# A change to a kernel

A Trainium2 kernel in Tile. Each change is traced through the code before it is run; then its result is given, and at the end why.

## The inputs

From the reference program:

~~~python
D_MODEL = 1024
BATCH = 1
SEQ = 1024
DEPTH = 2
DEC_BATCH = 8
DEC_SEQ = 8
PAST_LEN = 512
PAGE_SIZE = 128
N_META = 16
N_A_LAYERS = DEPTH // 2
N_B_LAYERS = DEPTH - N_A_LAYERS
H_A = 8
DK_A = D_MODEL // (2 * H_A)
DV_A = D_MODEL // H_A
CHUNK_A = 64
GATE_CAP = 15.0
H_B = 16
DH_B = D_MODEL // H_B
Q_BLOCK = 128
D_FF = -(-8 * D_MODEL // (3 * 256)) * 256
EPS = 1e-6
kernel_name = 'fox_mlstm_yoco_step'
_drawn_inputs = setup_inputs
def setup_inputs(seed: int = 0) -> dict:
    key = jax.random.key(seed)
    ks = jax.random.split(key, 32)
    f32 = jnp.float32
    n_pages = PAST_LEN // PAGE_SIZE
    n_phys = (DEC_BATCH * n_pages * 5) // 4
    HK, HV, HD = H_A * DK_A, H_A * DV_A, H_B * DH_B
    def nrm(k, shape, scale=1.0):
        return jax.random.normal(k, shape, f32) * scale
    def gain(k, shape):
        return 1.0 + 0.05 * jax.random.normal(k, shape, f32)
    page_table = jax.random.permutation(ks[8], n_phys)[:DEC_BATCH * n_pages].reshape(DEC_BATCH, n_pages).astype(jnp.int32)
    return {
        'x_prompt': nrm(ks[0], (BATCH, SEQ, D_MODEL)),
        'x_sample': nrm(ks[1], (DEC_BATCH, DEC_SEQ, D_MODEL)),
        'state_C': nrm(ks[2], (N_A_LAYERS, DEC_BATCH, H_A, DK_A, DV_A), 0.5),
        'state_n': nrm(ks[3], (N_A_LAYERS, DEC_BATCH, H_A, DK_A), 0.5),
        'state_m': nrm(ks[4], (N_A_LAYERS, DEC_BATCH, H_A)),
        'cache_k': nrm(ks[5], (n_phys, PAGE_SIZE, H_B, DH_B)),
        'cache_v': nrm(ks[6], (n_phys, PAGE_SIZE, H_B, DH_B)),
        'cache_logf': jax.nn.log_sigmoid(3.0 + nrm(ks[7], (n_phys, PAGE_SIZE, H_B))),
        'page_table': page_table,
        'meta_tokens': nrm(ks[9], (N_META, D_MODEL)),
        'norm_a': gain(ks[10], (N_A_LAYERS, D_MODEL)),
        'w_in_a': nrm(ks[11], (N_A_LAYERS, D_MODEL, 2 * HK + 2 * HV + 2 * H_A), D_MODEL ** -0.5),
        'b_ig_a': nrm(ks[12], (N_A_LAYERS, H_A), 0.5),
        'b_fg_a': 3.0 + nrm(ks[13], (N_A_LAYERS, H_A), 0.5),
        'mh_norm_a': gain(ks[14], (N_A_LAYERS, H_A, DV_A)),
        'w_out_a': nrm(ks[15], (N_A_LAYERS, HV, D_MODEL), HV ** -0.5),
        'norm_kv': gain(ks[16], (D_MODEL,)),
        'w_kvf': nrm(ks[17], (D_MODEL, 2 * HD + H_B), D_MODEL ** -0.5),
        'b_fg_b': 3.0 + nrm(ks[18], (H_B,), 0.5),
        'k_norm_b': gain(ks[19], (DH_B,)),
        'norm_b': gain(ks[20], (N_B_LAYERS, D_MODEL)),
        'w_qo_b': nrm(ks[21], (N_B_LAYERS, D_MODEL, HD + D_MODEL), D_MODEL ** -0.5),
        'q_norm_b': gain(ks[22], (N_B_LAYERS, DH_B)),
        'w_out_b': nrm(ks[23], (N_B_LAYERS, HD, D_MODEL), HD ** -0.5),
        'norm_ffn': gain(ks[24], (DEPTH, D_MODEL)),
        'w_gate_up': nrm(ks[25], (DEPTH, D_MODEL, 2 * D_FF), D_MODEL ** -0.5),
        'w_down': nrm(ks[26], (DEPTH, D_FF, D_MODEL), D_FF ** -0.5),
        'norm_final': gain(ks[27], (D_MODEL,)),
    }
def setup_inputs(seed=0):
    import zlib
    import numpy as np
    out = dict(_drawn_inputs(seed))
    spreads = {}
    factors = {'cache_logf': 2.945, 'norm_b': 8.0, 'q_norm_b': 8.0}
    for name, (base, spread) in spreads.items():
        noise = np.random.default_rng([zlib.crc32(name.encode()), seed]).standard_normal(out[name].shape)
        drawn = base * np.exp(spread * noise) if base else spread * noise
        out[name] = __import__('jax').numpy.asarray(drawn.astype(out[name].dtype))
    for name, factor in factors.items():
        out[name] = (out[name] * factor).astype(out[name].dtype)
    return out
~~~

## The kernel

This version passes the check below. Parts that the changes do not touch are left out, as marked.

~~~python
from contextlib import ExitStack
import concourse.bass as bass
import concourse.tile as tile
from concourse import mybir
from concourse.masks import make_identity
F32 = mybir.dt.float32
F32R = mybir.dt.float32r
I32 = mybir.dt.int32
AF = mybir.ActivationFunctionType
ALU = mybir.AluOpType
AX = mybir.AxisListType
PSUM = bass.MemoryType.PSUM
DRAM = bass.MemoryType.DRAM
P = 128
D = 1024
KT = D // P
NB, NQ = 8, 8
NS = NB * NQ
NM = 16
SEQ = 1024
T0 = NS + NM
T = T0 + SEQ
NP = NM + SEQ
TT = [(0, T0)] + [(T0 + P * i, T0 + P * (i + 1)) for i in range(SEQ // P)]
NT = len(TT)
GRP = [(0, 1, 2), (3, 4, 5), (6, 7, 8)]
TS = [(TT[g[0]][0], TT[g[-1]][1]) for g in GRP]
SL = max(b - a for a, b in TS)
HA, DK, DV = 8, 64, 128
HB, DH = 16, 64
DFF = 2816
NF = DFF // P
PAGE, NPG = 128, 4
PAST = PAGE * NPG
EPS = 1e-6
CAP = 15.0
NEG = -1.0e30
G_A, G_F, G_KV, G_B, G_FIN, G_MH = 0, 8, 24, 32, 40, 48
NG = 56
class Net:
    def __init__(self, ctx, tc, I, O):
        self.ctx, self.tc, self.nc, self.I, self.O = ctx, tc, tc.nc, I, O
        self.n = 0
    def pool(self, name, bufs=1, **kw):
# ... lines 45 to 47 left out
    def uid(self, s):
        self.n += 1
        return f"{s}_{self.n}"
    def mm3(self, ps, sh, sl, mh, ml, first, last):
        mm = self.nc.tensor.matmul
        mm(ps, sh, mh, start=first, stop=False)
        mm(ps, sh, ml, start=False, stop=False)
        mm(ps, sl, mh, start=False, stop=last)
    def consts(self):
        nc, I = self.nc, self.I
        c = self.ctx.enter_context(self.pool("const"))
        self.dram = self.ctx.enter_context(self.tc.tile_pool(name="scr", bufs=1, space=DRAM))
        self.c = c
        self.ident = c.tile([P, P], F32, name="ident")
# ... lines 62 to 67 left out
        self.cqP = c.tile([P, 8, HB], F32, name="cqP")
# ... lines 69 to 84 left out
    def load_w(self, pieces, g=None, nk=KT):
# ... lines 86 to 97 left out
        hi = self.wp.tile([P, nk, n], F32R, name=self.uid("whi"), tag="whi", bufs=self.wbufs[1])
        lo = self.wp.tile([P, nk, n], F32R, name=self.uid("wlo"), tag="wlo", bufs=self.wbufs[1])
        self.split(raw, hi, lo)
        return hi, lo
    def split(self, src, hi, lo):
        self.nc.scalar.copy(hi, src)
        self.nc.vector.tensor_tensor(out=lo, in0=src, in1=hi.bitcast(F32), op=ALU.subtract)
# ... lines 105 to 122 left out
        self.X[t] = tuple(
            self.xp.tile([P, KT, n], F32R, name=self.uid(f"x{t}{s}"), tag=f"x{t}{s}") for s in "hl"
        )
# ... lines 126 to 130 left out
        xh, xl = self.X[t]
        return xh[:, k, a:b], xl[:, k, a:b]
    def fm_cols(self, ps, wh, wl, t):
        xh, xl = self.X[t]
# ... lines 135 to 142 left out
        for i, (t0, t1) in enumerate(TT):
# ... lines 144 to 152 left out
        t0, t1 = TS[t]
# ... lines 154 to 163 left out
                s = sp.tile([P, SL], F32, name=self.uid("ns"), tag="ns")[:, :n]
# ... lines 165 to 168 left out
        ps = pp.tile([P, 512], F32, name=self.uid("nps"), tag="n", bufs=1)
# ... lines 170 to 182 left out
        xh, xl = self.new_x(t)
# ... lines 184 to 197 left out
        for t0, t1 in TS:
# ... lines 199 to 201 left out
        nc, tc, I, O, ctx = self.nc, self.tc, self.I, self.O, self.ctx
        self.consts()
        self.hD = self.dram.tile([P, KT, T], F32, name="hD")
        self.X = {}
# ... lines 206 to 251 left out
    nc, I = self.nc, self.I
# ... lines 253 to 255 left out
        for i, (t0, t1) in enumerate(TT):
# ... lines 257 to 290 left out
    nc, I, O = self.nc, self.I, self.O
# ... lines 292 to 341 left out
def cache_prep(self):
    nc, I = self.nc, self.I
# ... lines 344 to 346 left out
    with self.pool("cp") as sp, self.pool("cpp", space=PSUM) as pp:
# ... lines 348 to 354 left out
        cs = sp.tile([P, PAST], F32, name="cs")
        lt = sp.tile([P, PAST], F32, name="csl")
        on = sp.tile([P, PAST], F32, name="cso")
        ps = pp.tile([P, 512], F32, name="csps")
        for n in range(NPG):
            nc.tensor.transpose(ps[:, n * P : n * P + P], lp[:, n].rearrange("p b h -> p (b h)"), self.ident)
        nc.scalar.activation(lt, ps, AF.Copy, scale=-1.0)
# ... lines 362 to 367 left out
def recurrence(self, kp, v, gates, qkD):
    nc, I, O = self.nc, self.I, self.O
    tm, den, ssq = self.fin
    if True:
        bias = kp.tile([P, 16], F32, name="gbias")
        nc.scalar.dma_start(bias[:, :8], I["b_ig_a"][0].partition_broadcast(P))
        nc.scalar.dma_start(bias[:, 8:], I["b_fg_a"][0].partition_broadcast(P))
        m0 = kp.tile([HA, NB], F32, name="m0")
# ... lines 376 to 378 left out
        for j in range(4):
            for a in range(2):
                nc.gpsimd.affine_select(out=selP[:, j, a * 64 : a * 64 + 64], in_=selP[:, j, a * 64 : a * 64 + 64],
                                        compare_op=ALU.not_equal, fill=1.0, base=-(2 * j + a), pattern=[[0, 64]],
                                        channel_multiplier=1)
        selS = kp.tile([NS, 4, P], F32, name="selS")
        nc.gpsimd.memset(selS, 0.0)
        for j in range(4):
            for a in range(2):
                nc.gpsimd.affine_select(out=selS[:, j, a * 64 : a * 64 + 64], in_=selS[:, j, a * 64 : a * 64 + 64],
                                        compare_op=ALU.not_equal, fill=1.0, base=-((2 * j + a) * 8 + 7),
                                        pattern=[[0, 64]], channel_multiplier=1)
        cap = kp.tile([P, P], F32, name="cap")
        nc.gpsimd.memset(cap, 0.0)
        nc.gpsimd.affine_select(out=cap, in_=cap, compare_op=ALU.is_ge, fill=NEG, base=0, pattern=[[1, P]],
                                channel_multiplier=-1)
        cap0 = kp.tile([T0, T0], F32, name="cap0")
        nc.gpsimd.memset(cap0, 0.0)
        nc.gpsimd.affine_select(out=cap0, in_=cap0, compare_op=ALU.is_ge, fill=NEG, base=0, pattern=[[1, T0]],
                                channel_multiplier=-1)
        c4 = cap0[:, :NS].rearrange("p (b t) -> p b t", t=NQ)
        nc.gpsimd.affine_select(out=c4, in_=c4, compare_op=ALU.is_ge, fill=NEG, base=0, pattern=[[-8, 8], [0, 8]],
                                channel_multiplier=1)
        nc.gpsimd.affine_select(out=cap0[:, NS:], in_=cap0[:, NS:], compare_op=ALU.is_ge, fill=NEG, base=-NS,
                                pattern=[[0, NM]], channel_multiplier=1)
        bm = kp.tile([NS, NB], F32, name="bm")
        nc.gpsimd.memset(bm, 1.0)
        nc.gpsimd.affine_select(out=bm, in_=bm, compare_op=ALU.is_ge, fill=0.0, base=0, pattern=[[-8, 8]],
                                channel_multiplier=1)
        nc.gpsimd.affine_select(out=bm, in_=bm, compare_op=ALU.is_ge, fill=0.0, base=7, pattern=[[8, 8]],
                                channel_multiplier=-1)
# ... lines 410 to 413 left out
        with self.pool("rowsA") as rp, self.pool("rowsAp", bufs=2, space=PSUM) as pp:
# ... lines 415 to 421 left out
            for dst, src in ((li, gates[:, :, :8]), (lf, lf_)):
                for q in range(3):
                    ps = pp.tile([HA, 512], F32, name=self.uid("rps"), tag="r")
                    i0 = (0, 3, 6)[q]
                    base = TT[i0][0]
# ... lines 427 to 452 left out
            sm = lambda a: a[:, :NS].rearrange("p (c t) -> p c t", t=NQ)
# ... lines 454 to 500 left out
def chunk(self, i, rp, pp, kp, C, v, qkD, eD, wD, tm, mask, wcP, den, ssq, sp=None, wcS=None, bm=None):
    nc, I, O = self.nc, self.I, self.O
    t0, t1 = TT[i]
    L = t1 - t0
# ... lines 505 to 520 left out
        ps = pp.tile([P, 512], F32, name="n0p", tag="sps", bufs=2)
# ... lines 522 to 527 left out
    at = eb
# ... lines 529 to 558 left out
        ps = pp.tile([P, DV + 1], F32, name=f"cp{i}{j}", tag="cps")
# ... lines 560 to 570 left out
        ps = pp.tile([P, 2, DV + 1], F32, name=f"nps{i}{g}", tag="nps", bufs=3)
# ... lines 572 to 618 left out
        ps = pp.tile([P, P], F32, name="nnp", tag="cps")
# ... lines 620 to 626 left out
def norm_heads(self, t, v, rp):
# ... lines 628 to 637 left out
    nc.scalar.activation(f, f, AF.Sqrt, scale=1.0 / DV, bias=self.eps)
    nc.vector.reciprocal(f, f)
    nc.vector.tensor_tensor(out=f, in0=f, in1=rd, op=ALU.mult)
    for x, i in enumerate(GRP[t]):
        L = TT[i][1] - TT[i][0]
# ... lines 643 to 645 left out
def gate_heads(self, v, ogD):
    nc = self.nc
    with self.pool("gh", bufs=3) as gp, self.pool("ghp", bufs=3, space=PSUM) as pp:
        for t, grp in enumerate(GRP):
            yh, yl = self.new_x(t)
            g0, g1 = TS[t]
            n = g1 - g0
            for h in range(HA):
                og = gp.tile([P, SL], F32, name=self.uid("ogc"), tag="ogc", bufs=4)
# ... lines 655 to 665 left out
def ffn(self, H, l, after):
    nc, I = self.nc, self.I
    wg, wd = I["w_gate_up"][l], I["w_down"][l]
    CH = 2
    with self.pool(f"ffn{l}", bufs=2) as fp, self.pool(f"ffnp{l}", bufs=3, space=PSUM) as pp:
        acts = {}
        def gate_up(f):
            ah = fp.tile([P, T], F32R, name=f"ah{l}_{f}", tag="ah", bufs=4)
            al = fp.tile([P, T], F32R, name=f"al{l}_{f}", tag="al", bufs=4)
            ss = []
            for u in range(2):
                c0 = u * DFF + f * P
# ... lines 678 to 691 left out
        def down(c, after=None):
# ... lines 693 to 718 left out
def final(self, H, t, gr, sp, pp):
    nc, O = self.nc, self.O
    for i in GRP[t]:
        t0, t1 = TT[i]
        L = t1 - t0
        o = sp.tile([P, D], F32, name=self.uid("of"), tag="nq", bufs=2)
        ps = pp.tile([P, 2, 512], F32, name=self.uid("fin"), tag="n", bufs=1)
        r = sp.tile([P, 3], F32, name=self.uid("fr"), tag="fr", bufs=2)
        for g in range(2):
            for k in range(4):
                nc.tensor.transpose(ps[:L, g, k * P : k * P + P], H[:, 4 * g + k, t0:t1], self.ident)
        for g in range(2):
            nc.scalar.activation(o[:L, g * 512 : g * 512 + 512], ps[:L, g], AF.Square, accum_out=r[:L, g : g + 1])
        nc.vector.tensor_tensor(out=r[:L, 2:3], in0=r[:L, 0:1], in1=r[:L, 1:2], op=ALU.add)
        nc.scalar.activation(r[:L, 2:3], r[:L, 2:3], AF.Sqrt, scale=1.0 / D, bias=self.eps[:L])
        nc.vector.reciprocal(r[:L, 2:3], r[:L, 2:3])
        for g in range(2):
            gs = slice(g * 512, g * 512 + 512)
            nc.vector.scalar_tensor_tensor(out=o[:L, gs], in0=ps[:L, g], scalar=r[:L, 2:3], in1=gr[:L, gs],
                                           op0=ALU.mult, op1=ALU.mult)
        if i == 0:
            nc.sync.dma_start(O["y_sample"].rearrange("b t d -> (b t) d"), o[:NS])
        else:
            nc.sync.dma_start(O["y_prompt"][0, (i - 1) * P : i * P], o)
@_add(Net)
def phase_b(self, ys):
# ... lines 745 to 761 stand in the diff
            nc.gpsimd.dma_start(so[:, cs], t[:NS, 0, :])
            nc.gpsimd.dma_start(po[:NM, cs], t[NS:T0, 0, :])
            nc.gpsimd.dma_start(po[NM:, cs].rearrange("(i p) d -> p i d", p=P), t[:, 1:, :])
        flat = lambda a: a.rearrange("t h d -> t (h d)")
        for c in (3, 0, 1, 2):
            vs = fp.tile([P, NT, 256], F32, name=f"vst{c}", tag="vst", bufs=1)
            def evac(i, m, ps):
                nc.scalar.copy(vs[:m, i, :], ps[:m, :256])
                if c == 3:
                    nc.scalar.copy(lf[:m, i, :], ps[:m, 256:272])
# ... lines 772 to 783 stand in the diff
                ss = fp.tile([P, NT, 4], F32, name=self.uid("ss"), tag="ss")
                nc.gpsimd.memset(ss, 1.0)
                def evac(i, m, ps):
                    nc.scalar.copy(raw[:m, i, :], ps[:m, :256])
                    sq = fp.tile([P, 256], F32, name=self.uid("sqb"), tag="sqb")
                    nc.scalar.activation(sq[:m], ps[:m, :256], AF.Square)
                    nc.vector.tensor_reduce(out=ss[:m, i, :], in_=sq[:m].rearrange("p (h d) -> p h d", d=DH),
                                            op=ALU.add, axis=AX.X)
# ... lines 792 to 813 stand in the diff
    with ExitStack() as cw, self.pool("spp") as sp, self.pool("sp2", bufs=2) as s2, self.pool("gb", bufs=3) as fp, \
            self.pool("spps", bufs=2, space=PSUM) as pp:
        self.wpools(cw, 2, 3)
        self.attend_sample(sp, s2, pp, *self.sample_prep(sp), ys)
        for m in range(8):
            wh, wl = self.load_w([wqo[:, D + m * P : D + (m + 1) * P]], G_B)
            for t, (t0, t1) in enumerate(TS):
                ps = pp.tile([P, 512], F32, name=self.uid("bps"), tag="b", bufs=3)
                self.fm_cols(ps[:, : t1 - t0], wh, wl, t)
                s = fp.tile([P, SL], F32, name=self.uid("ogb"), tag="ogb")
                nc.scalar.activation(s[:, : t1 - t0], ps[:, : t1 - t0], AF.Sigmoid)
                nc.gpsimd.dma_start(self.og2D[m, :, t0:t1], s[:, : t1 - t0])
@_add(Net)
def forget(self, lf):
    nc, I, O = self.nc, self.I, self.O
    with self.pool("fg") as fp, self.pool("fgp", bufs=1, space=PSUM) as pp:
        bf = fp.tile([P, HB], F32, name="bf")
        nc.scalar.dma_start(bf, I["b_fg_b"].partition_broadcast(P))
        nc.vector.tensor_tensor(out=lf, in0=lf, in1=bf.unsqueeze(1).broadcast_to([P, NT, HB]), op=ALU.add)
        self.log_sigmoid(fp, lf, [P, NT, HB], "B")
        nc.gpsimd.dma_start(O["s_logf"].rearrange("b t h -> (b t) h"), lf[:NS, 0, :])
        nc.gpsimd.dma_start(self.lfD, lf[:NS, 0, :])
        nc.gpsimd.dma_start(O["p_logf"][0, :NM], lf[NS:T0, 0, :])
        nc.gpsimd.dma_start(O["p_logf"][0, NM:].rearrange("(i p) h -> p i h", p=P), lf[:, 1:, :])
        lt = fp.tile([HB, T], F32, name="ltB")
        for q in range(3):
            ps = pp.tile([HB, 512], F32, name=f"fgps{q}", tag="fg")
            g0, g1 = TS[q]
# ... lines 842 to 845 left out
        on = fp.tile([HB, NP], F32, name="onB")
# ... lines 847 to 850 left out
        ps = pp.tile([P, 8, HB], F32, name="fgcq", tag="fg")
# ... lines 852 to 855 left out
def softmax_rows(self, pool, s, n, mx, cq, tag, bufs=3):
    nc = self.nc
    L = s.shape[0]
    nb = pool.tile([P, 3], F32, name=self.uid("nb"), tag=f"nb{tag}", bufs=bufs)[:L]
    nc.vector.scalar_tensor_tensor(out=nb[:, 0:1], in0=mx, scalar=cq, in1=cq, op0=ALU.subtract, op1=ALU.subtract,
                                   reverse0=True)
    nc.scalar.activation(s[:, :n], s[:, :n], AF.Exp, bias=nb[:, 0:1], accum_out=nb[:, 1:2])
    nc.vector.reciprocal(nb[:, 2:3], nb[:, 1:2])
    nc.gpsimd.tensor_tensor(out=s[:, :n], in0=s[:, :n], in1=nb[:, 2:3].broadcast_to([L, n]), op=ALU.mult)
@_add(Net)
def sample_prep(self, sp):
    nc, I, O = self.nc, self.I, self.O
# ... lines 868 to 871 left out
    on = sp.tile([P, NQ], F32, name="cson")
# ... lines 873 to 880 left out
    cq = sp.tile([P, NB], F32, name="cqS")
# ... lines 882 to 891 left out
    return cq, ncn
@_add(Net)
def row_mask(self, tmp, out, n):
    nc = self.nc
    for h in range(P // n):
        x = tmp[:, h, :]
        nc.gpsimd.memset(x, 0.0)
        nc.gpsimd.affine_select(out=x, in_=x, compare_op=ALU.is_ge, fill=NEG, base=-n * h, pattern=[[-1, n]],
                                channel_multiplier=1)
        nc.gpsimd.affine_select(out=x, in_=x, compare_op=ALU.is_ge, fill=NEG, base=n * h + n - 1, pattern=[[0, n]],
                                channel_multiplier=-1)
    nc.vector.tensor_reduce(out=out, in_=tmp.rearrange("p h t -> p t h"), op=ALU.max, axis=AX.X)
@_add(Net)
def attend_sample(self, sp, s2, pp, cq, ncn, Y):
    nc, I, O = self.nc, self.I, self.O
    NK = PAST + NS
    dm = sp.tile([P, 4, DH], F32, name="dm")
    nc.gpsimd.memset(dm, 1.0)
    for c in range(4):
        x = dm[32 * c : 32 * c + 32]
        nc.gpsimd.affine_select(out=x, in_=x, compare_op=ALU.is_ge, fill=0.0, base=0, pattern=[[-8, 4], [0, DH]],
                                channel_multiplier=1)
        nc.gpsimd.affine_select(out=x, in_=x, compare_op=ALU.is_ge, fill=0.0, base=7, pattern=[[8, 4], [0, DH]],
# ... lines 915 to 929 stand in the diff
        for z in range(2):
            r = slice(z * 64, z * 64 + 64)
            for u in range(2):
                c = (2 * u + z) * NQ
                nc.vector.tensor_copy(Q[r, u::2, c : c + NQ], qt[r, u::2, bs])
        ps = pp.tile([P, PAST], F32, name=f"sps{b}", tag="s", bufs=1)
        vb = []
        for n in range(NPG):
            pg = self.pages[b * NPG + n]
            kp = s2.tile([P, D], F32, name=f"kp{b}{n}", tag="kp", bufs=3)
            nc.sync.dma_start(kp, I["cache_k"][bass.DynSlice(pg, 1)].rearrange("a p h d -> (a p) (h d)"))
            vp = s2.tile([P, D], F32, name=f"vp{b}{n}", tag="vp", bufs=5)
            nc.sync.dma_start(vp, I["cache_v"][bass.DynSlice(pg, 1)].rearrange("a p h d -> (a p) (h d)"))
            vb.append(vp)
            kT = s2.tile([P, 8, PAGE], F32, name=f"kT{b}{n}", tag="kT")
            for g in range(2):
                pk = pp.tile([P, 4, P], F32, name=f"ktp{b}{n}{g}", tag="kt")
                for j in range(4):
                    nc.tensor.transpose(pk[:, j, :], kp[:, (4 * g + j) * P : (4 * g + j + 1) * P], self.ident)
                (nc.scalar.copy if g else nc.vector.tensor_copy)(kT[:, 4 * g : 4 * g + 4, :], pk)
# ... lines 950 to 961 left out
        mx = s2.tile([P, 2], F32, name=f"mx{b}", tag="mx")
        nc.vector.tensor_tensor_reduce(out=s[:, :PAST], in0=ps, in1=nck, scale=1.0, scalar=NEG, op0=ALU.add,
                                       op1=ALU.max, accum_out=mx[:, 0:1])
        nc.vector.tensor_tensor_reduce(out=s[:, PAST:], in0=pn[:, :NS], in1=ncn[:, b, :], scale=1.0,
                                       scalar=mx[:, 0:1], op0=ALU.add, op1=ALU.max, accum_out=mx[:, 1:2])
        self.softmax_rows(s2, s, NK, mx[:, 1:2], cq[:, b : b + 1], "S", 2)
        pt = s2.tile([P, 5, P], F32, name=f"ptS{b}", tag="ptS", bufs=1)
        ps = pp.tile([P, 4, P], F32, name=f"ptp{b}", tag="kt")
        for n in range(NPG):
            nc.tensor.transpose(ps[:, n, :], s[:, n * P : n * P + P], self.ident)
        nc.vector.tensor_copy(pt[:, :4, :], ps)
        nc.tensor.transpose(pn[:NS, 64 : 64 + P], s[:, PAST:], self.ident)
        nc.vector.tensor_copy(pt[:NS, 4, :], pn[:NS, 64 : 64 + P])
        po = pp.tile([P, 512], F32, name=f"po{b}", tag="po", bufs=1)
        for n in range(NPG + 1):
            for c in range(4):
                src, m = (vb[n], P) if n < NPG else (vn, NS)
                nc.tensor.matmul(po[32 * c : 32 * c + 32, :256], pt[:m, n, 32 * c : 32 * c + 32],
                                 src[:, 256 * c : 256 * c + 256], start=(n == 0), stop=(n == NPG))
        od = s2.tile([P, 4, DH], F32, name=f"od{b}", tag="od", bufs=1)
        nc.vector.tensor_tensor(out=od, in0=po[:, :256].rearrange("p (x d) -> p x d", x=4), in1=dm, op=ALU.mult)
        o1 = s2.tile([P, DH], F32, name=f"o1{b}", tag="o1", bufs=1)
        nc.vector.tensor_reduce(out=o1, in_=od.rearrange("p x d -> p d x"), op=ALU.add, axis=AX.X)
        nc.tensor.transpose(po[:DH, 256 : 256 + P], o1, self.ident)
        ov = po[:DH, 256 : 256 + P].rearrange("d (j z q) -> d j z q", z=2, q=NQ)
# ... lines 987 to 993 stand in the diff
    for g in range(2):
        nm = sp.tile([P, NM], F32, name=f"nm{g}")
        cm = sp.tile([P, 1], F32, name=f"cm{g}")
        for h in range(8):
            hh = 8 * g + h
            nc.sync.dma_start(nm[h * NM : (h + 1) * NM], self.cD[hh, :NM].partition_broadcast(NM))
            nc.sync.dma_start(cm[h * NM : (h + 1) * NM], self.cD[hh, :NM].unsqueeze(1))
        nc.vector.tensor_tensor(out=nm, in0=nm, in1=m16, op=ALU.add)
        Q = sp.tile([P, 4, P], F32, name=f"qmt{g}", tag="qmt")
        nc.gpsimd.memset(Q, 0.0)
        for j in range(4):
            for z in range(2):
                r = slice(z * 64, z * 64 + 64)
                nc.vector.tensor_copy(Q[r, j, (2 * j + z) * NM : (2 * j + z + 1) * NM], qt[r, 4 * g + j, NS:])
        pn = pp.tile([P, 512], F32, name=f"mps{g}", tag="sn", bufs=1)
        for j in range(4):
            nc.tensor.matmul(pn[:, :NM], Q[:, j, :], kt[:, 4 * g + j, NS:], start=(j == 0), stop=(j == 3))
        s = s2.tile([P, NM], F32, name=f"sM{g}", tag="sM")
        mx = s2.tile([P, 2], F32, name=f"mxM{g}", tag="mx")
        nc.vector.tensor_tensor_reduce(out=s, in0=pn[:, :NM], in1=nm, scale=1.0, scalar=NEG, op0=ALU.add,
                                       op1=ALU.max, accum_out=mx[:, 0:1])
        self.softmax_rows(s2, s, NM, mx[:, 0:1], cm, "S", 2)
        nc.tensor.transpose(pn[:NM, 64 : 64 + P], s, self.ident)
        pt = s2.tile([NM, P], F32, name=f"ptM{g}", tag="ptM")
        nc.vector.tensor_copy(pt, pn[:NM, 64 : 64 + P])
        po = pp.tile([P, 4, 32], F32, name=f"pom{g}", tag="po", bufs=1)
        for j in range(4):
            nc.tensor.matmul(po[:, j, :], vm[:, (4 * g + j) * P : (4 * g + j + 1) * P], pt[:, j * 32 : j * 32 + 32],
                             start=True, stop=True)
        for z in range(2):
            r = slice(z * 64, z * 64 + 64)
# ... lines 1025 to 1038 stand in the diff
        nc.sync.dma_start(og0, self.og2D[:, :, :T0].rearrange("m p t -> p m t"))
        nc.vector.tensor_tensor(out=ys, in0=ys, in1=og0, op=ALU.mult)
# ... lines 1041 to 1146 stand in the diff
_OUTS = [("y_prompt", (1, 1024, 1024)), ("y_sample", (8, 8, 1024)), ("p_C", (1, 1, 8, 64, 128)),
         ("p_n", (1, 1, 8, 64)), ("p_m", (1, 1, 8)), ("p_k", (1, 1040, 16, 64)), ("p_v", (1, 1040, 16, 64)),
         ("p_logf", (1, 1040, 16)), ("s_C", (1, 8, 8, 64, 128)), ("s_n", (1, 8, 8, 64)), ("s_m", (1, 8, 8)),
         ("s_k", (8, 8, 16, 64)), ("s_v", (8, 8, 16, 64)), ("s_logf", (8, 8, 16))]
def body(tc, I, O):
    with ExitStack() as ctx:
        Net(ctx, tc, I, O).run()
def kernel(**inputs):
    import numpy as _np
    import concourse.bacc as _bacc
    from concourse import mybir as _mybir
    from concourse.bass_utils import run_bass_kernel_spmd as _run
    nc = _bacc.Bacc("TRN2", target_bir_lowering=False, num_devices=1)
    arrays, I, O = {}, {}, {}
    for name in _INS:
        a = _np.ascontiguousarray(inputs[name])
        arrays[f"in_{name}"] = a
        I[name] = nc.dram_tensor(f"in_{name}", a.shape, _mybir.dt.from_np(a.dtype), kind="ExternalInput").ap()
    for name, shape in _OUTS:
        O[name] = nc.dram_tensor(f"out_{name}", shape, F32, kind="ExternalOutput").ap()
    with tile.TileContext(nc) as tc:
        body(tc, I, O)
    r = _run(nc, [arrays], core_ids=[0])
    return tuple(r.results[0][f"out_{name}"] for name, _ in _OUTS)
~~~

## The check

Each version is built for the chip and then run in the instruction-level simulator with its race detector on. The run must end, and the outputs must be finite and agree with the reference within bounds. A version can fail by a data race, a semaphore race, a deadlock, NaN or inf, wrong values, a read of memory that it has not written, or a refusal by the build. The simulator fills memory that was never written with NaN and refuses most reads of bytes that still belong to an earlier tile. Tile gives a tile its slot at its first write; tiles of one tag take their slots in the order in which the code first writes them, while other ready work may be reordered; a deadlock over slots is found when the kernel is built.

## Change 1, to the kernel above

~~~diff
--- before.py
+++ after.py
@@ -745,17 +745,22 @@
     nc, I, O = self.nc, self.I, self.O
     wkv, wqo = I["w_kvf"], I["w_qo_b"][0]
     scr = lambda n, s: self.dram.tile(s, F32, name=n)
-    self.ktD, self.qtD, self.og2D = (scr(n, [8, P, T]) for n in ("ktD", "qtD", "og2D"))
-    self.vD = scr("vD", [P, NT, D])
-    self.vsD = scr("vsD", [NM, D])
+    self.kD, self.qD = ([scr(n + z, [8, P, NP]) for z in "hl"] for n in ("kD", "qD"))
+    self.kS, self.qS = (scr(n, [8, P, T0]) for n in ("kS", "qS"))
+    self.og2D = scr("og2D", [8, P, T])
+    self.vD = scr("vD", [NP, D])
+    self.vsD = scr("vsD", [NS, D])
     self.cD = scr("cD", [HB, NP])
     self.lfD = scr("lfD", [NS, HB])
     with ExitStack() as cw, self.pool("fb", bufs=2) as fp, self.pool("fbp", bufs=2, space=PSUM) as pp:
         self.wpools(cw, 3, 5)
-        gn = fp.tile([P, 2, DH], F32, name="gqk", bufs=1)
-        nc.scalar.dma_start(gn[:, 0, :], I["k_norm_b"].partition_broadcast(P))
-        nc.scalar.dma_start(gn[:, 1, :], I["q_norm_b"][0].partition_broadcast(P))
-        nc.vector.tensor_scalar_mul(gn[:, 1, :], gn[:, 1, :], DH ** -0.5)
+        gn = fp.tile([P, DH], F32, name="gk", bufs=1)
+        nc.scalar.dma_start(gn, I["k_norm_b"].partition_broadcast(P))
+        gc = fp.tile([P, 2], F32, name="gqk", bufs=1)
+        for z in range(2):
+            nc.scalar.dma_start(gc[z * DH : z * DH + DH, 0:1], I["k_norm_b"].unsqueeze(1))
+            nc.scalar.dma_start(gc[z * DH : z * DH + DH, 1:2], I["q_norm_b"][0].unsqueeze(1))
+        nc.vector.tensor_scalar_mul(gc[:, 1:2], gc[:, 1:2], DH ** -0.5)
         lf = fp.tile([P, NT, HB], F32, name="lfB", bufs=1)
         nc.gpsimd.memset(lf, 0.0)
         def out_rows(t, po, so, cs):
@@ -772,12 +777,12 @@
             self.tm_proj([wkv[:, D + 256 * c : D + 256 * c + (272 if c == 3 else 256)]], G_KV, pp, "b", 4, evac)
             cs = slice(256 * c, 256 * c + 256)
             out_rows(vs, flat(O["p_v"][0]), flat(O["s_v"].rearrange("b t h d -> (b t) h d")), cs)
-            nc.gpsimd.dma_start(self.vD[:T0, 0, cs], vs[:T0, 0, :])
-            nc.gpsimd.dma_start(self.vD[:, 1:, cs], vs[:, 1:, :])
-            nc.gpsimd.dma_start(self.vsD[:, cs], vs[NS:T0, 0, :])
+            nc.gpsimd.dma_start(self.vsD[:, cs], vs[:NS, 0, :])
+            nc.gpsimd.dma_start(self.vD[:NM, cs], vs[NS:T0, 0, :])
+            nc.gpsimd.dma_start(self.vD[NM:, cs].rearrange("(i p) d -> p i d", p=P), vs[:, 1:, :])
             if c == 3:
                 self.forget(lf)
-        for w, g, gi, dst in ((wkv, G_KV, 0, self.ktD), (wqo, G_B, 1, self.qtD)):
+        for w, g, gi, dst, dstS in ((wkv, G_KV, 0, self.kD, self.kS), (wqo, G_B, 1, self.qD, self.qS)):
             for c in range(4):
                 raw = fp.tile([P, NT, 256], F32, name=self.uid("raw"), tag="raw")
                 nc.gpsimd.memset(raw[NS:, 0, :], 0.0)
@@ -792,22 +797,35 @@
                 self.tm_proj([w[:, 256 * c : 256 * c + 256]], g, pp, "b", 4, evac)
                 nc.scalar.activation(ss, ss, AF.Sqrt, scale=1.0 / DH, bias=self.eps)
                 nc.vector.reciprocal(ss, ss)
+                gcol = gc[:, gi : gi + 1]
                 for q in range(3):
                     v4 = raw[:, 3 * q : 3 * q + 3, :].rearrange("p i (h d) -> p (i h) d", d=DH)
                     nc.vector.tensor_tensor(out=v4, in0=v4, in1=ss[:, 3 * q : 3 * q + 3, :].rearrange(
                         "p i h -> p (i h)").unsqueeze(2).broadcast_to([P, 12, DH]), op=ALU.mult)
-                    nc.gpsimd.tensor_tensor(out=v4, in0=v4, in1=gn[:, gi, :].unsqueeze(1).broadcast_to([P, 12, DH]),
-                                            op=ALU.mult)
                     for hp in range(2):
+                        f = 2 * c + hp
                         ps = pp.tile([P, 512], F32, name=self.uid("btp"), tag="bt")
                         g0, g1 = TS[q]
+                        n = g1 - g0
                         for i in GRP[q]:
                             t0, t1 = TT[i]
                             nc.tensor.transpose(ps[:, t0 - g0 : t1 - g0], raw[: t1 - t0, i, hp * P : hp * P + P],
                                                 self.ident[: t1 - t0, : t1 - t0])
-                        st = fp.tile([P, SL], F32, name=self.uid("bst"), tag="bst")
-                        nc.scalar.copy(st[:, : g1 - g0], ps[:, : g1 - g0])
-                        nc.gpsimd.dma_start(dst[2 * c + hp, :, g0:g1], st[:, : g1 - g0])
+                        hi = fp.tile([P, SL], F32R, name=self.uid("bhi"), tag="bhi")
+                        lo = fp.tile([P, SL], F32R, name=self.uid("blo"), tag="blo")
+                        nc.scalar.activation(hi[:, :n], ps[:, :n], AF.Copy, scale=gcol)
+                        nc.vector.scalar_tensor_tensor(out=lo[:, :n], in0=ps[:, :n], scalar=gcol,
+                                                       in1=hi[:, :n].bitcast(F32), op0=ALU.mult, op1=ALU.subtract)
+                        o = max(NS - g0, 0)
+                        for z, x in enumerate((hi, lo)):
+                            nc.gpsimd.dma_start(dst[z][f, :, g0 + o - NS : g1 - NS], x[:, o:n].bitcast(F32))
+                        if q == 0:
+                            st = fp.tile([P, T0], F32, name=self.uid("bst"), tag="bst")
+                            nc.vector.tensor_scalar(out=st, in0=ps[:, :T0], scalar1=gcol, scalar2=None, op0=ALU.mult)
+                            nc.gpsimd.dma_start(dstS[f], st)
+                    if gi == 0:
+                        nc.gpsimd.tensor_tensor(out=v4, in0=v4, in1=gn.unsqueeze(1).broadcast_to([P, 12, DH]),
+                                                op=ALU.mult)
                 if gi == 0:
                     out_rows(raw, flat(O["p_k"][0]), flat(O["s_k"].rearrange("b t h d -> (b t) h d")),
                              slice(256 * c, 256 * c + 256))
@@ -915,15 +933,15 @@
                                 channel_multiplier=-1)
     qt = sp.tile([P, 8, T0], F32, name="qtS")
     kt = sp.tile([P, 8, T0], F32, name="ktS")
-    for t, d in ((qt, self.qtD), (kt, self.ktD)):
-        nc.sync.dma_start(t, d[:, :, :T0].rearrange("m p t -> p m t"))
+    for t, d in ((qt, self.qS), (kt, self.kS)):
+        nc.sync.dma_start(t, d.rearrange("m p t -> p m t"))
     qb = []
     for z in range(2):
         q = sp.tile([P, 8, 32], F32, name=f"qb{z}")
         nc.gpsimd.memset(q, 0.0)
         qb.append(q)
     vn = sp.tile([NS, D], F32, name="vnS")
-    nc.sync.dma_start(vn, self.vD[:NS, 0, :])
+    nc.sync.dma_start(vn, self.vsD)
     for b in range(NB):
         bs = slice(b * NQ, (b + 1) * NQ)
         Q = qb[b % 2]
@@ -987,7 +1005,7 @@
         for z in range(2):
             nc.vector.tensor_copy(Y[z * 64 : z * 64 + 64, :, bs], ov[:, :, z, :])
     vm = sp.tile([NM, D], F32, name="vmS", tag="vnS")
-    nc.sync.dma_start(vm, self.vsD)
+    nc.sync.dma_start(vm, self.vD[:NM])
     m16 = sp.tile([P, NM], F32, name="m16")
     mi = sp.tile([P, P // NM, NM], F32, name="mi")
     self.row_mask(mi, m16, NM)
@@ -1025,14 +1043,20 @@
             nc.vector.tensor_copy(Y[r, 4 * g : 4 * g + 4, NS:T0], po[r, :, z * NM : z * NM + NM])
 KSPLIT = {1: (144,), 2: (272,), 3: (400,), 4: (272, 256), 5: (400, 256), 6: (400, 384), 7: (512, 400),
           8: (384, 384, 272)}
+QG = (0, 3, 1, 2)
+LEAD = 9
 @_add(Net)
 def attend_prompt(self, ys):
-    nc, I, O = self.nc, self.I, self.O
+    nc, tc = self.nc, self.tc
     with self.pool("ap", bufs=1) as sp, self.pool("ap2", bufs=2) as s2, self.pool("app", bufs=2, space=PSUM) as pp:
-        mask = sp.tile([P, P], F32, name="mneg")
-        nc.gpsimd.memset(mask, 0.0)
-        nc.gpsimd.affine_select(out=mask, in_=mask, compare_op=ALU.is_ge, fill=NEG, base=0, pattern=[[-1, P]],
+        mask = sp.tile([P, P], F32R, name="mneg")
+        idr = sp.tile([P, P], F32R, name="idr")
+        m0 = sp.tile([P, P], F32, name="m0")
+        nc.gpsimd.memset(m0, 0.0)
+        nc.gpsimd.affine_select(out=m0, in_=m0, compare_op=ALU.is_ge, fill=NEG, base=0, pattern=[[-1, P]],
                                 channel_multiplier=1)
+        nc.vector.tensor_copy(mask, m0)
+        nc.vector.tensor_copy(idr, self.ident)
         for t in range(3):
             self.new_x(t)
         og0 = sp.tile([P, KT, T0], F32, name="og0")
@@ -1041,106 +1065,163 @@
         self.split(ys, self.X[0][0][:, :, :T0], self.X[0][1][:, :, :T0])
         heads = {}
         def load(hp):
-            par = []
-            for nm, d in (("k", self.ktD), ("q", self.qtD)):
-                t = s2.tile([P, NP], F32, name=f"{nm}r{hp}", tag="rawP", bufs=1)
-                nc.sync.dma_start(t, d[hp, :, NS:])
-                th = s2.tile([P, NP], F32R, name=f"{nm}h{hp}", tag=f"{nm}h")
-                tl = s2.tile([P, NP], F32R, name=f"{nm}l{hp}", tag=f"{nm}l")
-                self.split(t, th, tl)
-                par.append((th, tl))
+            kq = []
+            for nm, d in (("q", self.qD), ("k", self.kD)):
+                for z in range(2):
+                    t = s2.tile([P, NP], F32R, name=f"{nm}{z}_{hp}", tag=f"{nm}{z}")
+                    nc.sync.dma_start(t.bitcast(F32), d[z][hp])
+                    kq.append(t)
+            ncb = []
+            for z in range(2):
+                t = s2.tile([P, NP], F32, name=f"ncb{z}_{hp}", tag=f"ncb{z}")
+                nc.sync.dma_start(t, self.cD[2 * hp + z].partition_broadcast(P))
+                ncb.append(t)
             cs = slice(hp * P, hp * P + P)
             vr = s2.tile([P, 9, P], F32, name=f"vr{hp}", tag="vr")
-            nc.sync.dma_start(vr[:, 1:, :], self.vD[:, 1:, cs])
-            nc.sync.dma_start(vr[:NM, 0, :], self.vsD[:, cs])
+            nc.sync.dma_start(vr[:, :8, :], self.vD[: 8 * P, cs].rearrange("(j p) d -> p j d", p=P))
+            nc.sync.dma_start(vr[:NM, 8, :], self.vD[8 * P :, cs])
             og = s2.tile([P, SEQ], F32, name=f"og{hp}", tag="ogP")
             nc.sync.dma_start(og, self.og2D[hp, :, T0:])
-            bias = []
-            for z in range(2):
-                h = 2 * hp + z
-                ncb = s2.tile([P, NP], F32, name=f"ncb{h}", tag=f"ncb{z}", bufs=1)
-                nc.sync.dma_start(ncb, self.cD[h].partition_broadcast(P))
-                ncm = s2.tile([P, 8, P], F32, name=f"ncm{h}", tag=f"ncm{z}", bufs=1)
-                nc.gpsimd.tensor_tensor(out=ncm, in0=ncb[:, NM:].rearrange("p (i k) -> p i k", k=P),
-                                        in1=mask.unsqueeze(1).broadcast_to([P, 8, P]), op=ALU.add)
-                bias.append((ncb, ncm))
-            heads[hp] = (*par, vr, og, bias)
-        def scores(hp, g, z, u):
-            (kh, kl), (qh, ql), _, _, bias = heads[hp]
-            h = 2 * hp + z
-            r = slice(z * 64, z * 64 + 64)
-            ncb, ncm = bias[z]
-            qb = 2 * g + u + 1
-            nk = NM + P * qb
-            q0 = NM + P * (qb - 1)
-            s = s2.tile([P, NP], F32, name=f"s{h}_{qb}", tag="s", bufs=8)
-            mx = s2.tile([P, 5], F32, name=f"mx{h}_{qb}", tag="mx", bufs=4)
-            at = 0
-            nmx = 0
-            for n in KSPLIT[qb]:
-                ps = pp.tile([P, 512], F32, name=f"sp{h}_{qb}_{at}", tag="sp", bufs=3)
-                self.mm3(ps[:, :n], qh[r, q0 : q0 + P], ql[r, q0 : q0 + P], kh[r, at : at + n], kl[r, at : at + n],
-                         True, True)
-                for a, b in ([(0, n)] if at + n < nk else [(0, n - P), (n - P, n)]):
-                    nc.vector.tensor_tensor_reduce(
-                        out=s[:, at + a : at + b], in0=ps[:, a:b],
-                        in1=ncm[:, qb - 1, :] if at + b == nk else ncb[:, at + a : at + b], scale=1.0,
-                        scalar=NEG if nmx == 0 else mx[:, nmx - 1 : nmx],
-                        op0=ALU.add, op1=ALU.max, accum_out=mx[:, nmx : nmx + 1])
-                    nmx += 1
-                at += n
-            self.softmax_rows(s2, s, nk, mx[:, nmx - 1 : nmx], self.cqP[:, qb - 1, h : h + 1], "P", 4)
-            return s
-        groups = [(hp, g) for hp in range(8) for g in range(4)]
-        load(0)
-        ready = {}
-        for z in range(2):
+            heads[hp] = (kq, ncb, vr, og)
+        rows = {}
+        def scores(hp, g):
+            (qh, ql, kh, kl), ncb, _, _ = heads[hp]
+            sm = s2.tile([P, 2, 2], F32, name=f"sm{hp}_{g}", tag="sm", bufs=4)
+            ss = {}
+            rows[hp, g] = (ss, sm)
             for u in range(2):
-                ready[0, z, u] = scores(0, 0, z, u)
-        for n, (hp, g) in enumerate(groups):
-            _, _, vr, og, _ = heads[hp]
-            todo = []
-            if n + 1 < len(groups):
-                if groups[n + 1][0] != hp:
+                qb = 2 * g + u + 1
+                nk = NM + P * qb
+                qs = slice(NM + P * (qb - 1), NM + P * qb)
+                for z in range(2):
+                    ss[z, u] = s2.tile([P, nk], F32, name=f"s{hp}_{qb}_{z}", tag=f"s{qb}")
+                mx = s2.tile([P, 2, 4], F32, name=f"mx{hp}_{qb}", tag="mx", bufs=4)
+                at = 0
+                for c, n in enumerate(KSPLIT[qb]):
+                    ps = [pp.tile([P, 512], F32, name=f"sp{hp}_{qb}_{c}_{z}", tag=f"sp{z}", bufs=1) for z in range(2)]
+                    diag = at + n == nk
+                    for x, (a, b) in enumerate(((qh, kh), (qh, kl), (ql, kh))):
+                        for z in range(2):
+                            r = slice(z * 64, z * 64 + 64)
+                            nc.tensor.matmul(ps[z][:, :n], a[r, qs], b[r, at : at + n], start=(x == 0),
+                                             stop=(x == 2 and not diag))
+                    if diag:
+                        for x in range(2):
+                            for z in range(2):
+                                r = slice((x ^ z) * 64, (x ^ z) * 64 + 64)
+                                nc.tensor.matmul(ps[z][:, n - P : n], idr[r], mask[r], start=False, stop=(x == 1))
+                    for z in range(2):
+                        nc.vector.tensor_tensor_reduce(
+                            out=ss[z, u][:, at : at + n], in0=ps[z][:, :n], in1=ncb[z][:, at : at + n], scale=1.0,
+                            scalar=NEG if c == 0 else mx[:, z, c - 1 : c], op0=ALU.add, op1=ALU.max,
+                            accum_out=mx[:, z, c : c + 1])
+                    at += n
+                    if diag:
+                        nb = s2.tile([P, 2], F32, name=f"nb{hp}_{qb}", tag="nb", bufs=4)
+                        cq = self.cqP[:, qb - 1, 2 * hp : 2 * hp + 2]
+                        nc.gpsimd.tensor_tensor(out=nb, in0=cq, in1=mx[:, :, c], op=ALU.subtract)
+                        nc.gpsimd.tensor_tensor(out=nb, in0=nb, in1=cq, op=ALU.subtract)
+                        for z in range(2):
+                            nc.scalar.activation(ss[z, u], ss[z, u], AF.Exp, bias=nb[:, z : z + 1],
+                                                 accum_out=sm[:, u, z : z + 1])
+                    yield
+        def units(hp, g):
+            _, _, vr, og = heads[hp]
+            ss, sm = rows[hp, g]
+            po = pp.tile([P, 512], F32, name=f"op{hp}_{g}", tag="op")
+            nf = 2 * g + 1
+            out = []
+            for j0 in range(0, nf, 2):
+                tail = j0 + 1 == nf
+                hold = {}
+                def turn(j0=j0, tail=tail, hold=hold):
+                    pt = pp.tile([P, 2, 2, 256], F32, name=f"tp{hp}_{g}_{j0}", tag="tp")
+                    th = s2.tile([P, 2, 2, 256], F32, name=f"th{hp}_{g}_{j0}", tag="th", bufs=3)
+                    hold["th"] = th
+                    for x in range(1 if tail else 2):
+                        for z in range(2):
+                            for u in range(2):
+                                nc.tensor.transpose(pt[:, x, z, u * P : u * P + P],
+                                                    ss[z, u][:, (j0 + x) * P : (j0 + x + 1) * P], self.ident)
+                    if not tail:
+                        nc.scalar.copy(th, pt)
+                        return
+                    for z in range(2):
+                        nc.tensor.transpose(pt[:, 1, 0, z * P : z * P + P], ss[z, 1][:, nf * P : (nf + 1) * P],
+                                            self.ident)
+                    for z in range(2):
+                        for u in range(2):
+                            nc.tensor.transpose(pt[:NM, 1, 1, (2 * z + u) * 32 : (2 * z + u) * 32 + 32],
+                                                ss[z, u][96:, (nf + u) * P : (nf + u) * P + NM],
+                                                self.ident[96:, 96:])
+                    f = lambda a: a.rearrange("p x z q -> p (x z q)")
+                    nc.scalar.copy(f(th)[:, :768], f(pt)[:, :768])
+                    nc.vector.tensor_copy(th[:NM, 1, 1, :P], pt[:NM, 1, 1, :P])
+                def prod(j0=j0, tail=tail, hold=hold):
+                    th = hold["th"]
+                    mm = nc.tensor.matmul
+                    ds = [slice(z * 64, z * 64 + 64) for z in range(2)]
+                    for x in range(1 if tail else 2):
+                        for z in range(2):
+                            mm(po[ds[z], :256], vr[:, j0 + x, ds[z]], th[:, x, z], start=(j0 + x == 0), stop=False)
+                    if not tail:
+                        return
+                    for z in range(2):
+                        mm(po[ds[z], P:256], vr[:, nf, ds[z]], th[:, 1, 0, z * P : z * P + P], start=False, stop=False)
+                    for u in range(2):
+                        for z in range(2):
+                            c = (2 * z + u) * 32
+                            mm(po[ds[z], u * P + 96 : u * P + P], vr[:NM, nf + u, ds[z]], th[:NM, 1, 1, c : c + 32],
+                               start=False, stop=True)
+                    r = s2.tile([P, 2, 2], F32, name=f"r{hp}_{g}", tag="r")
+                    nc.vector.reciprocal(r, sm)
+                    for u in range(2):
+                        for z in range(2):
+                            mm(po[ds[z], 256 + u * P : 256 + u * P + P], r[:, u, z : z + 1].broadcast_to([P, DH]),
+                               self.ident, start=True, stop=True)
+                    y = s2.tile([P, 256], F32, name=f"y{hp}_{g}", tag="y")
+                    nc.vector.tensor_tensor(out=y, in0=po[:, :256], in1=og[:, 256 * g : 256 * g + 256], op=ALU.mult)
+                    nc.vector.tensor_tensor(out=y, in0=po[:, 256:], in1=y, op=ALU.mult)
+                    c0 = T0 + 256 * g
+                    for t, (t0, t1) in enumerate(TS):
+                        a, b = max(c0, t0), min(c0 + 256, t1)
+                        if a < b:
+                            xh, xl = self.X[t]
+                            xs = slice(a - t0, b - t0)
+                            ya = y[:, a - c0 : b - c0]
+                            nc.gpsimd.tensor_copy(xh[:, hp, xs], ya)
+                            nc.gpsimd.tensor_tensor(out=xl[:, hp, xs], in0=ya, in1=xh[:, hp, xs].bitcast(F32),
+                                                    op=ALU.subtract)
+                out.append((turn, prod))
+            return out
+        groups = [(hp, g) for hp in range(8) for g in QG]
+        nu = sum(g + 1 for _, g in groups)
+        ns = sum(len(KSPLIT[2 * g + 1]) + len(KSPLIT[2 * g + 2]) for _, g in groups)
+        def pieces():
+            for hp, g in groups:
+                yield from scores(hp, g)
+        with tc.manual_schedule(engines={mybir.EngineType.PE}):
+            load(0)
+            todo = pieces()
+            made = done = 0
+            late = None
+            for hp, g in groups:
+                if g == QG[0] and hp < 7:
                     load(hp + 1)
-                todo = [(z, u) for u in range(2) for z in range(2)]
-            ss = {(z, u): ready.pop((n, z, u)) for z in range(2) for u in range(2)}
-            po = pp.tile([P, 256], F32, name=f"op{hp}_{g}", tag="op", bufs=2)
-            last = 2 * g + 2
-            ths = {}
-            def turn(kb):
-                k0, m = (0, NM) if kb == 0 else (NM + P * (kb - 1), P)
-                us = max(kb - (2 * g + 1), 0)
-                pt = pp.tile([P, 2, 256], F32, name=f"tp{hp}_{g}_{kb}", tag="tp", bufs=3)
-                for z in range(2):
-                    for u in range(us, 2):
-                        nc.tensor.transpose(pt[:m, z, u * P : u * P + P], ss[z, u][:, k0 : k0 + m], self.ident)
-                th = s2.tile([P, 2, 256], F32, name=f"th{hp}_{g}_{kb}", tag="th", bufs=4)
-                c = slice(us * P, 256)
-                (nc.vector.tensor_copy if kb % 5 == 4 else nc.scalar.copy)(th[:m, :, c], pt[:m, :, c])
-                ths[kb] = (th, m, c)
-            turn(0)
-            turn(1)
-            for kb in range(last + 1):
-                while todo and (4 - len(todo)) * (last + 1) <= 4 * kb:
-                    z, u = todo.pop(0)
-                    ready[n + 1, z, u] = scores(*groups[n + 1], z, u)
-                th, m, c = ths.pop(kb)
-                for z in range(2):
-                    d = slice(z * 64, z * 64 + 64)
-                    nc.tensor.matmul(po[d, c], vr[:m, kb, d], th[:m, z, c], start=(kb == 0), stop=(kb == last))
-                if kb + 2 <= last:
-                    turn(kb + 2)
-            for z, u in todo:
-                ready[n + 1, z, u] = scores(*groups[n + 1], z, u)
-            y = s2.tile([P, 256], F32, name=f"y{hp}_{g}", tag="y")
-            nc.vector.tensor_tensor(out=y, in0=po, in1=og[:, 256 * g : 256 * g + 256], op=ALU.mult)
-            c0 = T0 + 256 * g
-            for t, (t0, t1) in enumerate(TS):
-                a, b = max(c0, t0), min(c0 + 256, t1)
-                if a < b:
-                    xh, xl = self.X[t]
-                    self.split(y[:, a - c0 : b - c0], xh[:, hp, a - t0 : b - t0], xl[:, hp, a - t0 : b - t0])
+                first = True
+                us = None
+                for k in range(g + 1):
+                    while made < ns and made < LEAD + done * ns // nu:
+                        next(todo, None)
+                        made += 1
+                    if us is None:
+                        us = units(hp, g)
+                    us[k][0]()
+                    if late:
+                        late()
+                    late = us[k][1]
+                    done += 1
+            late()
 _INS = ["x_prompt", "x_sample", "state_C", "state_n", "state_m", "cache_k", "cache_v", "cache_logf", "page_table",
         "meta_tokens", "norm_a", "w_in_a", "b_ig_a", "b_fg_a", "mh_norm_a", "w_out_a", "norm_kv", "w_kvf", "b_fg_b",
         "k_norm_b", "norm_b", "w_qo_b", "q_norm_b", "w_out_b", "norm_ffn", "w_gate_up", "w_down", "norm_final"]
~~~

### Trace

1. The diff, hunk by hunk.
- Scratch: `kD`, `qD` become hi/lo pairs [8,128,1040]; new `kS`, `qS` [8,128,80]; `vD` [1040,1024], `vsD` [64,1024]; gains `gn` [128,64], `gc` [128,2].
- V stores: sample rows to `vsD`, meta and prompt rows to `vD`.
- K/Q loop: PSUM tag `bt` is read by ScalarE (`hi`) and VectorE (`lo`, `st`); the `gn` multiply moves after the transposes.
- `attend_sample`: loads from `qS`, `kS`, `vsD`, `vD[:NM]`.
- `attend_prompt`: F32R `mask`, `idr`; `load` DMAs into `t.bitcast(F32)`; scores in PSUM `sp0`, `sp1`; tags `s1`..`s8`, `th`, `tp`, `op`; PE under `manual_schedule` with `LEAD = 9`, `QG = (0, 3, 1, 2)`.

2. K/Q stores. TS is (0,336), (336,720), (720,1104). For q=0, o=64: destination 0:272, source 64:336. For q=1: 272:656; for q=2: 656:1040. All 1040 columns are written for f=0..7. `gcol` is indexed by partition, which after the transpose is z*64+d, as `gc` is loaded. `dstS[f]` takes `ps[:, :T0]`. The late `gn` multiply writes `v4` after the transposes read it, which Tile orders as write-after-read.

3. F32R operands. The Trainium skill (DMA: Bandwidth & Descriptors) states that a float32r destination always casts, and that casts need the GpSimd queue. The `nc.sync` loads write `t.bitcast(F32)` from F32 scratch, so no cast is asked for. Do F32R matmuls accept tiles whose bytes a DMA wrote as F32? The Trainium skill does not say. The GpSimd write `tensor_copy(xh[:, hp, xs], ya)` into F32R is also new; `y` and `X` are in SBUF, so the memory is legal. Both stay open as build risks.

4. PSUM space in `app`. `sp0` and `sp1` take 1 bank each; `op` is 2 KiB × 2 = 2 banks; `tp` is 4096 B × 2 = 4 banks. The total is 8 of 8.

5. SBUF in `ap2`, bytes per partition. q0,q1,k0,k1: 4×2×4160 = 33280; `ncb`: 16640; `vr`: 9216; `og`: 8192; `s1`..`s8`: columns sum to 8×16+128×36 = 4736, ×4×2 = 37888; `th`: 12288; `y`: 2048. About 117 KiB. The old tags held about 33280+4160+9216+8192+8320+8192+33280+8192+2048, about 112 KiB. Growth is about 5 KiB; the other live pools are left out, so no total can be formed.

6. Score banks and row tiles. The Trainium skill (PSUM — Partial Sum Buffer) warns that two row tiles must not write one bank at once. `ps[z]` is first written from rows `z*64`. The mask pair uses `r = (x ^ z)*64`: x=0 gives row tile z, the same tile as the scores; x=1 gives the other row tile, into the same bank `ps[z]`. PE order: (ps0, rows 0), (ps1, rows 64), (ps0, rows 64), (ps1, rows 0). The third follows the first on another row tile with one matmul between them. The second occupies rows 64, which the third needs, but the code holds no semaphore between the first and the third, and Tile gives PE pairs queue order only. Matmuls start and end in program order, yet that does not forbid overlap. On the next chunk `ps[0]` is reused only after the VectorE reduce releases the slot, so that pair is ordered.

7. The same question in `turn` and `prod`. In the tail, `pt[:, 1, 0, ...]` lies at byte 2048 (bank 1) and is written by full 128-row transposes. `pt[:NM, 1, 1, ...]` lies at byte 3072, the same bank, and is written directly afterwards by transposes of `ss[z, u][96:, ...]` with `self.ident[96:, 96:]`, a 32-row tile at row 96. A full-array tile overlaps every row group, and the four small ones share one row tile. In `prod` the `vr[:NM, ...]` matmuls use rows 0–15 after full-row ones, and the full-row `r` matmuls follow. No pair there sits on disjoint rows, so step 6 holds the only disjoint pair.

8. Values of the mask. `idr[r].T @ mask[r]` over both halves sums to `mask`, added at `ps[:, n-P:n]`, keys nk−128..nk, the diagonal block. `idr` zeros times −1e30 give zero. Correct.

9. Key blocks are now 128-aligned from key 0. For g, nf=2g+1; `ss[z,0]` has 16+128·nf columns, `ss[z,1]` has 16+128(nf+1). Blocks 0..nf−1 are full for both; block nf is full for u=1 only. The 16-key remnants begin at 128(nf+u), relative diagonal keys 112..127, visible only to query rows ≥112, inside rows 96:128. `vr[:NM, nf+u]` for g=3, u=1 is block 8, loaded from `vD[1024:]`. `f(pt)[:, :768]` covers x=0 and (1,0), all written. `th[:NM,1,1,:P]` covers the four 32-column pieces.

10. Accumulation in `po`. `start=True` comes only at j0+x=0, once per half z, on different quadrants. The `r` matmuls set `start=True` in the same bank after the last accumulating write; that clears bits, not data. `po[ds[z], 256+u*P+q]` equals `r[q,u,z]`, matching columns u*128+q of `po[:, :256]`. Each `y` op has a single PSUM input. The step-0 stationary operand `broadcast_to([P, DH])` is new, and the Trainium skill does not say whether it is accepted.

11. Pacing. Pieces per group: g0 2, g3 5, g1 3, g2 4, so 14 per hp, ns=112; units 1,4,2,3, nu=80. Target is 9+floor(1.4·done), for done 0..10: 9,10,11,13,14,16,17,18,20,21,23. Need: g0 (done 0) 2; g3 (1) 7; g1 (5) 10; g2 (7) 14; hp1 g0 (10) 16. Scores always precede their turns. At the end made caps at 112.

12. Slot reuse of `s{qb}` (2 slots, both z of one hp). hp1's g0 pieces 15,16 are traced at done=5; hp0's g0 turn was done 0. hp1's g3 pieces 17–18 (qb7) come at done 6,7; hp0's g3 turns were done 1–4. hp1's g1 pieces 22,23 at done 10; hp0's g1 turns done 5,6. hp1's g2 pieces 25–28 begin at done 12; turns were done 7–9. Every release comes earlier in PE order.

13. Other slots. `load(hp+1)` is traced at done=10hp; hp+1's first piece comes at 10hp+5. `load(2)` at done 10 reuses hp0's slots: q, k and `ncb` were last read by piece 14; `vr` and `og` by the late `prod` of done 9, which is traced after `load(2)` but depends on no load of hp2, so the DMA simply waits. `sm` has 4 slots: hp1 g0 first writes at done 5, and hp0 g0's reciprocal was traced at done 1; hp1 g3 writes at done 7, release at done 5; hp1 g1 writes at done 10, release at 7; hp1 g2 at done 13, release at 10. `tp`, `th`, `op` rotate within their bufs. No cycle forms.

14. Weighing. Indices, values, pacing and slots close. No fault is certain on every schedule. The open points, in order met: legality of the F32R and broadcast operands at build (steps 3, 10), then the mask matmul into `ps[z]` from the second row tile (step 6). That last is the riskiest access. What stands between the two writes is the interleaved matmul on `ps[1]`, produced by `(x ^ z)`, which holds the row tile that the second write needs, so the second write queues behind it. That is an ordering by array occupancy, not by semaphore, and the detector may not credit it. The forecast is a pass by a modest margin, with a PSUM bank conflict as the likeliest failure and a build refusal next.

Verdict before the run: it passes the check (chance of passing: 52 in 100).

### Result

The version failed with a data race.

~~~text
PsumBankConflict: PSUM bank conflict (core 0): PE WRITE(sp0_1_0_0_18430) and the earlier PE WRITE(sp0_1_0_0_18430) both use PSUM bank 0, partitions 0-31, and nothing orders them: the earlier instruction is PE instruction #12157 and engine PE is only synchronized with PE instructions through #12102. PSUM collision: two Tensor Engine matmuls from different row tiles (stationary operands at SBUF partitions 0 and 64, tiling mode 64x128) write the same PSUM bank quadrant (partitions 0-127 and 0-127) without ordering. The PE array runs different row tiles of one tiling mode concurrently; on trn2 this is NRT error 1004 (PSUM_COLLISION) at 4 or more fp32 columns per matmul and silently wrong sums at 1-2 columns.
Prior Instruction I-18438 :  PE Matmult wait:S[DVE_49]>=1464 out=[dt.float32@sp0_1_0_0_18430_set+16:[[512, 128], [1, 128]]] in=[dt.float32r@mneg_18370_set:[[128, 64], [1, 128]], dt.float32r@idr_18371_set:[[128, 64], [1, 128]]] start_tensor_calc=False stop_tensor_calc=False tile_size=(64, 128) tile_position=(0, 0) 
Current Instruction I-18440 :  PE Matmult out=[dt.float32@sp0_1_0_0_18430_set+16:[[512, 128], [1, 128]]] in=[dt.float32r@mneg_18370_set+8192:[[128, 64], [1, 128]], dt.float32r@idr_18371_set+8192:[[128, 64], [1, 128]]] start_tensor_calc=False stop_tensor_calc=True tile_size=(64, 128) tile_position=(64, 0)  update:S[PE_49]+=9
~~~

## Trying a fix

Step 6 found it: I-18438 and I-18440 are the mask pair into `ps[0]`, `sp0_1_0_0`, tile positions (0, 0) and (64, 0), mode 64x128. Step 14's array occupancy orders nothing: the earlier instruction is PE #12157, and PE is only synchronized through #12102. `ps[1]` has the mirrored pair; one 64-row matmul cannot hold the mask's 128 rows.

~~~diff
--- before.py
+++ after.py
@@ -1107,8 +1107,6 @@
                                              stop=(x == 2 and not diag))
                     if diag:
-                        for x in range(2):
-                            for z in range(2):
-                                r = slice((x ^ z) * 64, (x ^ z) * 64 + 64)
-                                nc.tensor.matmul(ps[z][:, n - P : n], idr[r], mask[r], start=False, stop=(x == 1))
+                        for z in range(2):
+                            nc.tensor.matmul(ps[z][:, n - P : n], idr, mask, start=False, stop=True)
                     for z in range(2):
                         nc.vector.tensor_tensor_reduce(
~~~

One 128-row matmul per bank adds the same mask and uses every row group, so no two row tiles of one tiling mode share a score bank. Space, pacing and slots stay unchanged. The risk is the change from 64-row to 128-row tiles within a bank; the earlier kernel's `po` already mixed 16-row and 128-row matmuls and passed. The reported race came at the first score piece, so `turn` and `prod` may still hide a fault. Chance of passing: 77 in 100.

The patched version stopped with an error in the simulator.

~~~text
RuntimeError: I-18622: start=False matmul into op0_0_18572 outside an open accumulation group in that PSUM bank (none started, already stopped, or the data belongs to another group): missing start=True?
~~~

### A second try, on top of the first

The first fault is gone: the run passes I-18440's place without a bank conflict, and a fault that it hid now shows. Counted on from tile `op0_0_18572` in code order, I-18622 is the seventh matmul of the first `prod` (hp 0, g 0): two with `start=True`, two into `P:256`, two remnants for u=0, then u=1, z=0. The remnant for u=0, z=0 (I-18620) carries `stop=True` and closes the group over that half of `po`, although its columns are only 96 to 127. The remnant for u=1, with `start=False`, then finds no open group. Change 1's line `start=False, stop=True)` sets this off. Each half needs one stop, on its last write, u=1. A second `start=True` would overwrite the sums. The score groups already stop once per bank.

~~~diff
--- before.py
+++ after.py
@@ -1171,5 +1171,5 @@
                             c = (2 * z + u) * 32
                             mm(po[ds[z], u * P + 96 : u * P + P], vr[:NM, nf + u, ds[z]], th[:NM, 1, 1, c : c + 32],
-                               start=False, stop=True)
+                               start=False, stop=(u == 1))
                     r = s2.tile([P, 2, 2], F32, name=f"r{hp}_{g}", tag="r")
                     nc.vector.reciprocal(r, sm)
~~~

Each half of `po` now stays open until its u=1 remnant, its last accumulating write; the `r` matmuls then open and close groups of their own. Nothing else moves. The main risk is the unreached remainder: the broadcast `r` operand, reading `po[:, :256]` after later starts in its bank, and output values. Starts clear bits and not data, and the `pk` transposes already rely on that, so a pass is more likely than not. Chance of passing: 77 in 100.

The patched version passed the check.

The run confirms both hunks together, in the simulator only, not on a chip. The mask hunk cures the bank conflict, and the mask stays on the tensor engine. It gives up the side-by-side 64-row mask matmuls for a 128-row one per bank. The `stop` hunk was not tested alone; it only meets the simulator's group rule and is not shown to change anything on a chip. The printed lines show no other place to mend.

## Why change 1 failed

The rule for the first fault comes from the Trainium skill (PSUM — Partial Sum Buffer): different row tiles must not write one PSUM bank at the same time, and software must order them. Before the change, `mm3` used one `r` per PSUM tile, and no matmul added the mask: GpSimd folded it into `ncm`, which VectorE added to the scores.

The second fault is one of group flags. Here, in the simulator, a `stop=True` on one half of `po` closes the whole group that a `start=True` opened over that half, even if it names fewer columns, and the later `start=False` write to that half needs an open group. The same page reports that `last_mm` has no observable effect on hardware, so this refusal does not show wrong sums on a chip. Before the change, `po` stopped only at `kb == last`, once per half.

That page reports error 1004 at 4 or more fp32 columns, and the mask matmuls write 128; whether their interleaving collides on a chip was not run.

The trace in hindsight. Step 6 found the pair: "the code holds no semaphore between the first and the third". Step 14 then discounted it with "which holds the row tile that the second write needs, so the second write queues behind it". That assumed that an intervening matmul on rows 64 to 127 guarantees that the rows-0 write has finished, though one matmul's drain can overlap the next one's fill. The PE order is fixed by the code, so the unordered pair was certain in every diagonal chunk. Step 14 rightly ranked a PSUM bank conflict as the likeliest failure, but its "No fault is certain on every schedule" is false, and the forecast should have been a failure.

Step 10 followed only `start=True` through `po` and missed the early `stop=True`, a second certain refusal.

The operands that steps 3 and 10 left open as build risks (DMA into `t.bitcast(F32)`, `broadcast_to([P, DH])`) remain in the patched version, which builds and passes the simulator. The counts in steps 2, 4 and 11 to 13 hold.

To carry over. When a change adds matmuls whose operands are sliced to fewer than 128 partitions, list the operands' start partition for every matmul that writes each PSUM tile. Two row tiles of one tiling mode on one bank and quadrant with no wait or explicit drain between them are a conflict, and a matmul to another bank issued in between does not order them. Follow `stop` as well as `start`: only the last accumulating write of a group should carry it.
